# A change to a kernel

A Trainium2 kernel in Tile. Each change is traced through the code before it is run; then its result is given, and at the end why.

## The inputs

From the reference program:

~~~python
D_MODEL = 1024
BATCH = 1
SEQ = 512
DEPTH = 2
GRID_W = 64
CTX_LEN = 256
N_EVEN = (DEPTH + 1) // 2
N_ODD = DEPTH // 2
S5_WIDTH = D_MODEL // 2
S5_GROUP = 16
S5_GROUPS = S5_WIDTH // S5_GROUP
S5_STATE = 64
NA_WIDTH = D_MODEL - S5_WIDTH
NA_HEAD_DIM = 64
NA_HEADS = NA_WIDTH // NA_HEAD_DIM
NA_WIN_R = 8
NA_WIN_C = 16
IN_WIDTH = S5_WIDTH + 3 * NA_WIDTH
MIX_WIDTH = S5_WIDTH + NA_WIDTH
D_FF = 4 * D_MODEL
N_MOD = 6
EPS = 1e-6
NEG_INF = -1e30
kernel_name = 'hybrid_s5_natten_fnet_dit_trunk'
_drawn_inputs = setup_inputs
def setup_inputs(seed: int = 0) -> dict:
    key = jax.random.key(seed)
    ks = jax.random.split(key, 24)
    f32 = jnp.float32
    def nrm(k, shape, std):
        return jax.random.normal(k, shape, f32) * std
    G, P, H = S5_GROUPS, S5_STATE, S5_GROUP
    x = nrm(ks[0], (BATCH, SEQ, D_MODEL), 1.0)
    c = nrm(ks[1], (BATCH, D_MODEL), 1.0)
    ctx = nrm(ks[2], (BATCH, CTX_LEN, D_MODEL), 1.0)
    c_ctx = nrm(ks[3], (D_MODEL,), 1.0)
    w_mod = nrm(ks[4], (DEPTH, D_MODEL, N_MOD * D_MODEL), 0.5 * D_MODEL ** -0.5)
    b_mod = nrm(ks[5], (DEPTH, N_MOD * D_MODEL), 0.02)
    norm_g = 1.0 + nrm(ks[6], (DEPTH, 4, D_MODEL), 0.05)
    w_in = nrm(ks[7], (N_EVEN, D_MODEL, IN_WIDTH), D_MODEL ** -0.5)
    w_out_even = nrm(ks[8], (N_EVEN, MIX_WIDTH, D_MODEL), MIX_WIDTH ** -0.5)
    s5_lam_re = -0.5 + nrm(ks[9], (N_EVEN, 2, G, P), 0.01)
    s5_lam_im = math.pi * jnp.arange(P, dtype=f32) + nrm(ks[10], (N_EVEN, 2, G, P), 0.01)
    s5_log_dt = jax.random.uniform(ks[11], (N_EVEN, 2, G), f32, minval=math.log(1e-3), maxval=math.log(1e-1))
    s5_b_re = nrm(ks[12], (N_EVEN, 2, G, P, H), (2.0 * H) ** -0.5)
    s5_b_im = nrm(ks[13], (N_EVEN, 2, G, P, H), (2.0 * H) ** -0.5)
    s5_c_re = nrm(ks[14], (N_EVEN, 2, G, H, P), (2.0 * P) ** -0.5)
    s5_c_im = nrm(ks[15], (N_EVEN, 2, G, H, P), (2.0 * P) ** -0.5)
    s5_d = nrm(ks[16], (N_EVEN, S5_WIDTH), 1.0)
    s5_w_glu = nrm(ks[17], (N_EVEN, S5_WIDTH, S5_WIDTH), S5_WIDTH ** -0.5)
    na_rpb = nrm(ks[18], (N_EVEN, NA_HEADS, 2 * NA_WIN_R - 1, 2 * NA_WIN_C - 1), 0.1)
    w_fourier = nrm(ks[19], (N_ODD, D_MODEL, D_MODEL), D_MODEL ** -0.5)
    w_ff1 = nrm(ks[20], (DEPTH, D_MODEL, D_FF), D_MODEL ** -0.5)
    w_ff2 = nrm(ks[21], (DEPTH, D_FF, D_MODEL), D_FF ** -0.5)
    return {'x': x, 'c': c, 'ctx': ctx, 'c_ctx': c_ctx, 'w_mod': w_mod, 'b_mod': b_mod, 'norm_g': norm_g,
            'w_in': w_in, 'w_out_even': w_out_even, 's5_lam_re': s5_lam_re, 's5_lam_im': s5_lam_im,
            's5_log_dt': s5_log_dt, 's5_b_re': s5_b_re, 's5_b_im': s5_b_im, 's5_c_re': s5_c_re,
            's5_c_im': s5_c_im, 's5_d': s5_d, 's5_w_glu': s5_w_glu, 'na_rpb': na_rpb,
            'w_fourier': w_fourier, 'w_ff1': w_ff1, 'w_ff2': w_ff2}
def setup_inputs(seed=0):
    import zlib
    import numpy as np
    out = dict(_drawn_inputs(seed))
    spreads = {}
    factors = {'s5_lam_re': 8.0,
     's5_b_re': 3.148,
     's5_b_im': 3.249,
     's5_c_re': 3.163,
     's5_c_im': 3.212,
     'na_rpb': 8.0}
    for name, (base, spread) in spreads.items():
        noise = np.random.default_rng([zlib.crc32(name.encode()), seed]).standard_normal(out[name].shape)
        drawn = base * np.exp(spread * noise) if base else spread * noise
        out[name] = __import__('jax').numpy.asarray(drawn.astype(out[name].dtype))
    for name, factor in factors.items():
        out[name] = (out[name] * factor).astype(out[name].dtype)
    return out
~~~

## The kernel

This version passes the check below. Parts that the changes do not touch are left out, as marked.

~~~python
import math
from contextlib import ExitStack
import concourse.bass as bass
import concourse.tile as tile
from concourse import mybir
F32 = mybir.dt.float32
F32R = mybir.dt.float32r
U32 = mybir.dt.uint32
I32 = mybir.dt.int32
AF = mybir.ActivationFunctionType
ALU = mybir.AluOpType
AX = mybir.AxisListType
PSUM = bass.MemoryType.PSUM
DRAM = bass.MemoryType.DRAM
D = 1024
S = 512
C = 256
FF = 4096
EPS = 1e-6
MULT, ADD, SUB, MAX, MIN = ALU.mult, ALU.add, ALU.subtract, ALU.max, ALU.min
MAGIC = 12582912.0
PI_LO = 3.1415925
TURN = 4294966784.0
# ... lines 24 to 28 left out
class Weights:
    SIZE = 2056
    def __init__(self, nc, raws, pairs):
        self.nc, self.pools = nc, {"wraw": raws, "whi": pairs, "wlo": pairs}
        self.n = {"wraw": 0, "whi": 0, "wlo": 0}
    def _tile(self, dt, tag, n0, n1):
        n = self.n[tag]
        self.n[tag] += 1
        pool = self.pools[tag][n % len(self.pools[tag])]
        t = pool.tile([128, self.SIZE], dt, tag=tag, name=f"{tag}{n}", bufs=self.pools[tag].count(pool))
        return t[:, 0:n0 * n1].rearrange("p (a b) -> p a b", a=n0)
    def raw(self, src, n0, n1):
        t = self._tile(F32, "wraw", n0, n1)
        if src is not None:
            self.nc.sync.dma_start(t, src)
        return t
    def slot(self, n0, n1):
        return self._tile(F32R, "whi", n0, n1), self._tile(F32R, "wlo", n0, n1)
    def split(self, t, n0, n1, pair=None):
        hi, lo = pair or self.slot(n0, n1)
        self.nc.scalar.copy(hi, t)
        self.nc.vector.tensor_tensor(lo, t, hi.bitcast(F32), SUB)
        return hi, lo
    def pair(self, src, n0, n1, pair=None):
        return self.split(self.raw(src, n0, n1), n0, n1, pair)
    def table(self, hi_lo, n0, n1):
        parts = self.slot(n0, n1)
        for t, src in zip(parts, hi_lo):
            self.nc.gpsimd.dma_start(t, src)
        return parts
def interleave(*gens):
    live = list(gens)
    while live:
        for g in list(live):
            for _ in range(g[1]):
                try:
                    next(g[0])
                except StopIteration:
                    live.remove(g)
                    break
def chain(*gens):
    for g in gens:
        yield from g
def trunk(tc, I, out, dump=None):
    nc = tc.nc
    V, A, P, T, SY = nc.vector, nc.scalar, nc.gpsimd, nc.tensor, nc.sync
    es = ExitStack()
    def pool(name, bufs=1, side=None, space=None):
        if space is DRAM:
            return tc.tile_pool(name=name, bufs=bufs, space=space)
        kw = {} if space is None else {"space": space}
        return tc.tile_pool(name=name, bufs=bufs, side=side, reuse_waits="tile", **kw)
    def mm3(ps, lh, ll, rh, rl, start, stop):
        T.matmul(ps, lh, rh, start=start, stop=False)
        T.matmul(ps, lh, rl, start=False, stop=False)
        T.matmul(ps, ll, rh, start=False, stop=stop)
    with es:
# ... lines 86 to 91 left out
        W = Weights(nc, [wp, wp], [wp, wp])
        def ps_mm(nm="mm"):
            return ps.tile([128, 512], F32, tag="mm", name=nm, bufs=6)
        def ps_t(nm="pt"):
            return ps.tile([128, 512], F32, tag="pt", name=nm, bufs=2)
        def big(tag, dt, nm, n=4096):
            return bigp.tile([128, n], dt, tag=tag, name=nm)
        sx = ExitStack()
        s5 = sx.enter_context(pool("s5", side="right"))
        K0 = s5.tile([128, 234], F32, name="K0")
# ... lines 102 to 105 left out
        ident = cst.tile([128, 128], F32, name="ident")
        A.dma_start(ident, I["ident"])
        ones = cst.tile([128, 128], F32, name="ones")
        P.memset(ones, 1.0)
        vec = cst.tile([128, 6, 8], F32, name="vec")
        A.dma_start(vec, I["vec"])
        mhalf = cst.tile([128, 1], F32, name="mhalf")
        P.memset(mhalf, -0.5)
        quart = s5.tile([128, 1], I32, name="quart")
        P.memset(quart, 1 << 30)
        nidx = s5.tile([128, 98], I32, name="nidx")
        cs = cst.tile([128, 8, 2], F32, name="cs")
        csr = s5.tile([128, 8, 4], F32R, name="csr")
        A.activation(cs, cT, AF.Tanh, scale=0.5)
# ... lines 120 to 123 left out
        def rstd(src, junk):
            ss = sml.tile([128, 1], F32, tag="ss", name="ss")
            A.activation(junk, src, AF.Square, accum_out=ss)
            ms = sml.tile([128, 1], F32, tag="ms", name="ms")
            P.tensor_scalar(ms, ss, 1.0 / D, EPS, MULT, ADD)
            r = sml.tile([128, 1], F32, tag="rstd", name="rstd")
            P.tensor_tensor(r, ms, mhalf, ALU.pow)
            return r
        def split_to(hi, lo, src):
            A.copy(hi, src)
            V.tensor_tensor(lo, src, hi.bitcast(F32), SUB)
        def gemv_sum(p, layer, slot, bias):
            acc = p.tile([128, D], F32, tag="gacc", name="gacc", bufs=1)
            if bias:
                P.memset(acc, 0.0)
                SY.dma_start(acc[0:1], I["b_mod"][layer:layer + 1, slot * D:(slot + 1) * D])
            for k2 in range(4):
                w = W.raw(I["w_mod"][layer, k2 * 256:(k2 + 1) * 256, slot * D:(slot + 1) * D]
                          .rearrange("(k p) n -> p k n", p=128), 2, D)
                for j in range(2):
                    cw = cs[:, 2 * k2 + j, 0:1]
                    if bias or k2 or j:
                        V.scalar_tensor_tensor(acc, w[:, j], cw, acc, MULT, ADD)
                    else:
                        V.tensor_scalar(acc, w[:, j], cw, None, MULT)
                yield
            return acc
        def gemv_row(p, layer, slot, dst, norm, plus):
            acc = yield from gemv_sum(p, layer, slot, True)
            SY.dma_start(dst, I["norm_g"][layer, norm:norm + 1].to_broadcast([128, D]))
            for hf in range(2):
                pg = ps_t("grow")
                cols = slice(hf * 512, hf * 512 + 512)
                T.matmul(pg, ones, acc[:, cols], start=True, stop=True)
                if plus:
                    V.scalar_tensor_tensor(dst[:, cols], pg, 1.0, dst[:, cols], ADD, MULT)
                else:
                    V.tensor_tensor(dst[:, cols], pg, dst[:, cols], MULT)
            yield
        def gemv_cols(p, layer, slot, dst, b, g):
            acc = yield from gemv_sum(p, layer, slot, False)
            pg = ps_t("gcol")
            for k in range(8):
                T.matmul(pg[:, 2 * k:2 * k + 2], acc[:, k * 128:k * 128 + 128], ones[:, 0:2], start=True, stop=True)
            if g is None:
                V.tensor_tensor(dst, pg[:, 0:16:2], vec[:, b], ADD)
            else:
                V.scalar_tensor_tensor(dst, pg[:, 0:16:2], 1.0, vec[:, b], ADD, ADD)
                V.tensor_tensor(dst, dst, vec[:, g], MULT)
            yield
# ... lines 174 to 176 left out
        XY = s5.tile([128, 2, 64, 9], F32, name="XY")
        FK = s5.tile([128, 2, 64, 8], F32, name="FK")
        Fi = s5.tile([128, 32], I32, name="Fi")
        lam8 = s5.tile([128, 32], F32, name="lam8")
        dT = s5.tile([16, 32], F32, name="dT")
        def win(i):
            return W.pair(I["w_in"][0, :, i * 256:(i + 1) * 256].rearrange("(k p) n -> p k n", p=128), 8, 256)
        def proj(dst, wh, wl, xh, xl):
            for k in range(8):
                mm3(dst, wh[:, k], wl[:, k], xh[:, k], xl[:, k], k == 0, k == 7)
# ... lines 187 to 190 left out
        def load_mod(k):
            wm = wmp.tile([128, 8, 2, 128], F32, tag="wm", name="wm")
            for s_, slot in enumerate((1, 0)):
                SY.dma_start(wm[:, :, s_], I["w_mod"][0, :, slot * D + k * 128: slot * D + (k + 1) * 128]
                             .rearrange("(k p) n -> p k n", p=128))
            return wm
        wms = {0: load_mod(0)}
        xt = []
        for t in range(6):
            src = I["xP"][t * 128:(t + 1) * 128] if t < 4 else I["ctx"][(t - 4) * 128:(t - 3) * 128]
            x_ = st1.tile([128, D], F32, name=f"xt{t}")
            (A if t % 2 else SY).dma_start(x_, src)
            xt.append(x_)
        wms[1] = load_mod(1)
        def cmul(dre, dim_, src, bre, bim, t1, t2):
            V.tensor_tensor(t1, src, bre, MULT)
            V.tensor_tensor(t2, src, bim, MULT)
            V.tensor_tensor(dre, t1[:, 0], t2[:, 1], SUB)
            V.tensor_tensor(dim_, t1[:, 1], t2[:, 0], ADD)
        with pool("s5t", side="right") as st:
            def small(nm, n=64):
                return st.tile([128, n], F32, name=nm)
            A.dma_start(dT, I["s5d"])
            A.dma_start(nidx, I["nidx"])
            xs, xn, xp = small("xs"), small("xn"), small("xp")
            def exp_small(dst, src):
                V.tensor_scalar(xs, src, 88.0, -87.0, MIN, MAX)
                V.tensor_scalar(xn, xs, 1.0 / math.log(2.0), MAGIC, MULT, ADD)
                V.tensor_scalar(xn, xn, MAGIC, None, SUB)
                V.scalar_tensor_tensor(xs, xn, -LN2A, xs, MULT, ADD)
                V.scalar_tensor_tensor(xs, xn, -LN2B, xs, MULT, ADD)
                V.tensor_scalar(xp, xs, 1.0 / 5040.0, None, MULT)
                for f in (720.0, 120.0, 24.0, 6.0, 2.0, 1.0):
                    V.scalar_tensor_tensor(xp, xp, 1.0 / f, xs, ADD, MULT)
                V.tensor_scalar(xn, xn, 8388608.0 + 127.0, None, ADD)
                V.tensor_scalar(xn.bitcast(U32), xn.bitcast(U32), 23, None, ALU.logical_shift_left)
                V.scalar_tensor_tensor(dst, xp, 1.0, xn, ADD, MULT)
# ... lines 228 to 255 left out
            pw = st.tile([128, 2, 64, 9], F32, name="pw")
# ... lines 257 to 260 left out
            t1 = st.tile([128, 2, 64, 8], F32, name="ct1")
            t2 = st.tile([128, 2, 64, 8], F32, name="ct2")
# ... lines 263 to 284 left out
            fx = st.tile([128, 2, 64], F32, name="fx")
# ... lines 286 to 293 left out
        su = drp.tile([S, 8, 98], F32, name="su")
        kd = drp.tile([8, 16, 4, 240], F32, name="kd")
        Ac = s5.tile([128, 8, 2], F32, name="Ac")
        Bc = s5.tile([128, 8, 2], F32, name="Bc")
        P.tensor_scalar(bm1, bm1, 1.0, 1.0, MULT, ADD)
        wu = [win(0), win(1)]
        for t in range(6):
            j = zp.tile([128, D], mybir.dt.bfloat16, tag="sq", name="sq", bufs=1)
            V.tensor_scalar(xt[t], xt[t], rstd(xt[t], j), None, MULT)
        pul = [ps_mm("pul") for _ in range(4)]
        def mod_cols(k):
            wm = wms.pop(k)
            wmh = wmp.tile([128, 8, 256], F32R, tag="wmh", name="wmh")
            wml = wmp.tile([128, 8, 256], F32R, tag="wml", name="wml")
# ... lines 308 to 316 left out
            gr = zp.tile([4, 256], F32, tag="gr", name="gr")
# ... lines 318 to 322 left out
        def x_cols(k):
            for i, (hi, lo, t0, n) in enumerate(((lh, ll, 0, 4), (ch, cl, 4, 2))):
                pt = ps_t("ptx")[:, 0:n * 128]
                for j in range(n):
                    T.transpose(pt[:, j * 128:j * 128 + 128], xt[t0 + j][:, k * 128:(k + 1) * 128], ident)
                z = zp.tile([128, 512], F32, tag="z", name="z")[:, 0:n * 128]
                A.activation(hi[:, k], pt, AF.Identity, bias=Bc[:, k, i:i + 1], scale=Ac[:, k, i:i + 1])
                A.activation(z, hi[:, k].bitcast(F32), AF.Identity, bias=Bc[:, k, i:i + 1], scale=-1.0)
                V.scalar_tensor_tensor(lo[:, k], pt, Ac[:, k, i:i + 1], z, MULT, ADD)
# ... lines 332 to 345 left out
        gh = gp.tile([128, 4, S], F32, name="gh")
        qT = gp.tile([128, 4, S], F32, name="qT")
        kT = gp.tile([128, 4, S], F32, name="kT")
        kcT = gp.tile([128, 4, C], F32, name="kcT")
        vl = gp.tile([128, 5, 512], F32, name="vl")
        vc = gp.tile([128, 2, 512], F32, name="vc")
        s5b = sx.enter_context(pool("s5b", side="right"))
        for mt in range(4):
            uT = s5b.tile([128, 8, 98], F32, tag=f"t{1 + mt % 2}", name="uT")
# ... lines 355 to 399 left out
        def s5_params(b):
            g0 = b * 4
            BC = s5b.tile([128, 4, 2, 4, 16], F32, tag="BC", name="BC")
            for hf in range(2):
                SY.dma_start(BC[hf * 64:hf * 64 + 64], I["s5bc"][:, b])
            R = s5b.tile([128, 2, 4, 98], I32, tag="R", name="R", bufs=2)
# ... lines 406 to 410 left out
            Q = s5b.tile([128, 2, 4, 16, 8], F32, tag="Q", name="Q")
            CA = s5b.tile([128, 2, 4, 9, 16], F32, tag="CA", name="CA", bufs=2)
            for d in range(2):
                tmp = s5b.tile([128, 576], F32, tag="qt", name="qt")[:, 0:512].rearrange("p (g h s) -> p g h s", g=4, h=16)
# ... lines 415 to 422 left out
            Qt = s5b.tile([128, 4, 2, 2, 64], F32, tag="Qt", name="Qt", bufs=2)
# ... lines 424 to 429 left out
            for d in range(2):
                tmp = s5b.tile([128, 576], F32, tag="qt", name="qt").rearrange("p (g e h) -> p g e h", g=4, e=9)
# ... lines 432 to 439 left out
            for g2 in range(2):
                kp = ps_t("kp")[0:16].rearrange("p (j d e h) -> p j d e h", j=2, d=2, e=8)
                Kh = s5b.tile([16, 2, 15, 16], F32, tag="Kh", name="Kh")
                dd = s5b.tile([16, 2, 16], F32, tag="dd", name="dd")
# ... lines 444 to 455 left out
            M = s5b.tile([128, 4, 128], F32, tag="M", name="M")
# ... lines 457 to 461 left out
        def s5_scan(b):
# ... lines 463 to 465 left out
            U = s5b.tile([128, 4, 98], F32, tag="U", name="U", bufs=2)
            SY.dma_start(U, su[g0 * 16:g0 * 16 + 64].rearrange("(g h) i j -> (h i) g j", g=4))
            dl = s5b.tile([128, 4, 66], F32, tag="dl", name="dl")
            dc = s5b.tile([128, 4, 32], F32, tag="dc", name="dc")
# ... lines 470 to 478 left out
            t1 = s5b.tile([128, 2, 4, 98], F32, tag="t1", name="t1")
            t2 = s5b.tile([128, 2, 4, 98], F32, tag="t2", name="t2")
# ... lines 481 to 484 left out
            zl = s5b.tile([128, 2, 4, 66], F32, tag="zl", name="zl")
            zc = s5b.tile([128, 2, 4, 32], F32, tag="zc", name="zc")
# ... lines 487 to 490 left out
            def scan(z, dec):
                zf, df = z.rearrange("p c g n -> p c (g n)"), dec.rearrange("p g n -> p (g n)")
                for c in range(2):
                    V.tensor_tensor_scan(zf[0:64, c], df[0:64], zf[0:64, c], 0.0, MULT, ADD)
                    V.tensor_tensor_scan(zf[64:128, c, ::-1], df[64:128, ::-1], zf[64:128, c, ::-1], 0.0, MULT, ADD)
# ... lines 496 to 500 left out
            t1 = s5b.tile([128, 2, 4, 66], F32, tag="t1", name="t1")
            t2 = s5b.tile([128, 2, 4, 66], F32, tag="t2", name="t2")
# ... lines 503 to 505 left out
            St = s5b.tile([128, 2, 4, 64], F32, tag="St", name="St")
# ... lines 507 to 516 left out
            if b % 2 == 0:
                s5_scan.y8 = s5b.tile([64, 8, 128], F32, tag="y8", name="y8")
# ... lines 519 to 529 left out
        def s5_gen():
            for b in range(8):
                yield from s5_scan(b)
                if b + 2 < 8:
                    yield from s5_params(b + 2)
# ... lines 535 to 537 left out
        wd = drp.tile([8, 5, 8, 15, 8], F32, name="wd")
# ... lines 539 to 550 left out
        def row(tag, nm):
            return rowp.tile([128, D], F32, tag=tag, name=nm)
        G1 = row("ra", "G1")
        A2, B2, A4, B4 = (rowp.tile([128, 8], F32, name=n) for n in ("A2", "B2", "A4", "B4"))
        mixx = ExitStack()
        mixp = mixx.enter_context(pool("mixp", side="right"))
        mh = mixp.tile([128, 8, S], F32R, name="mh")
        ml = mixp.tile([128, 8, S], F32R, name="ml")
        nab = mx.enter_context(pool("nab"))
        RM = big("acc", F32, "RM")
# ... lines 561 to 570 left out
        bias = []
# ... lines 572 to 579 left out
        def na_gen():
# ... lines 581 to 592 left out
            def scores(i):
# ... lines 594 to 596 left out
                if h == 0:
                    sums[ct] = sml.tile([128, 8], F32, tag="sm", name="sm")
# ... lines 599 to 604 left out
                nm = sml.tile([128, 1], F32, tag="nm", name="nm")
                V.tensor_reduce(nm, sc[:, 0:w], AX.X, MAX, negate=True)
                A.activation(pes[i % 3][:, 0:w], sc[:, 0:w], AF.Exp, bias=nm, accum_out=sums[ct][:, h:h + 1])
            def turn(i):
                pt = ps_t("ptp").rearrange("p (j n) -> p j n", j=4)
                for j, (o, _, _) in enumerate(cts[i // 8][3]):
                    T.transpose(pt[:, j], pes[i % 3][:, o:o + 128], ident)
                A.copy(pTs[i % 2], pt)
            def values(i):
                ct, h = divmod(i, 8)
                if h == 0:
                    outs[ct] = ps_mm("po").rearrange("p (h d) -> p h d", h=8)
                for j, (_, kn, vv) in enumerate(cts[ct][3]):
                    T.matmul(outs[ct][:, h], pTs[i % 2][0:kn, j], vv[:, h * 64:h * 64 + 64], start=(j == 0), stop=(j == 3))
                if h == 7:
                    rs = sml.tile([128, 8], F32, tag="rs", name="rs")
                    V.reciprocal(rs, sums[ct])
                    V.tensor_tensor(ots.rearrange("p (h d) -> p h d", h=8), outs[ct],
                                    rs[:, :, None].to_broadcast([128, 8, 64]), MULT)
            def to_mix(ct):
                pt = ps_t("pto").rearrange("p (j n) -> p j n", j=4)
                for j in range(4):
                    T.transpose(pt[:, j], ots[:, j * 128:j * 128 + 128], ident)
                split_to(mh[:, 4:8, ct * 128:ct * 128 + 128], ml[:, 4:8, ct * 128:ct * 128 + 128], pt)
            for i in range(38):
                if i < 32:
# ... lines 631 to 638 left out
        def glu_gen():
            gHL = big("acc", F32R, "gHL").rearrange("p (c k n) -> p c k n", c=2, k=4)
            gH, gL = gHL[:, 0], gHL[:, 1]
            for k in range(4):
                e1 = nab.tile([128, 512], F32, tag="e1", name="e1")
# ... lines 644 to 647 left out
                V.tensor_tensor(e1, e1, y, MULT)
                A.activation(e2, e1, AF.Tanh, scale=math.sqrt(2.0 / math.pi))
                V.scalar_tensor_tensor(y, e2, 1.0, y, ADD, MULT)
                A.activation(y, y, AF.Copy, scale=0.25)
                split_to(gH[:, k], gL[:, k], y)
                yield
            wh, wl = W.pair(I["w_glu"].rearrange("(k p) n -> p k n", p=128), 4, 512)
            yield
            for m in range(4):
# ... lines 657 to 660 left out
                tz = nab.tile([128, 512], F32, tag="e1", name="tz")
                A.activation(tz, pz, AF.Tanh)
                V.scalar_tensor_tensor(tz, tz, 1.0, gh[:, m], ADD, MULT)
                split_to(mh[:, m], ml[:, m], tz)
                yield
        def wout(i, pair=None):
            hf, kk = divmod(i, 2)
            return W.pair(I["w_out"][kk * 512:kk * 512 + 512, hf * 512:hf * 512 + 512]
                          .rearrange("(k p) n -> p k n", p=128), 4, 512, pair)
        wo = {}
        def side_gen():
            yield from gemv_row(nab, 0, 2, G1, 1, False)
            yield from gemv_cols(nab, 0, 4, A2, 0, 4)
            yield from gemv_cols(nab, 0, 3, B2, 1, None)
            for i in range(3):
                wo[i] = wout(i)
                yield
# ... lines 678 to 683 left out
        h = hp.tile([128, 4, D], F32, name="h")
        wkp = es.enter_context(pool("wkp"))
        def wide(nm):
            return wkp.tile([128, D], F32, tag="rt", name=nm, bufs=3)
        def residual(t, src, G):
            tm = wide("tm")
            V.scalar_tensor_tensor(tm, src, rstd(src, tm), G, MULT, MULT)
            V.tensor_tensor(h[:, t], h[:, t], tm, ADD)
        def normed(t):
            m = wide("m")
            V.tensor_scalar(m, h[:, t], rstd(h[:, t], m), None, MULT)
            return m
        def halves(t):
            return t.rearrange("p (c n) -> p c n", c=2)[:, :, 0:2048].rearrange("p c (k n) -> p c k n", k=8)
        def to_cols(i, ns, Ac, Bc, hi, lo):
            for k0 in range(0, 8, 2):
                pt = ps_t("ptn").rearrange("p (j n) -> p j n", j=2)
                for j in range(2):
                    k = k0 + j
                    for t in range(2):
                        T.transpose(pt[:, j, t * 128:t * 128 + 128], ns[2 * i + t][:, k * 128:(k + 1) * 128], ident)
                for j in range(2):
                    k = k0 + j
                    z = wkp.tile([128, 512], F32, tag="z", name="z", bufs=2)[:, 0:256]
                    A.activation(hi[:, i, k], pt[:, j], AF.Identity, bias=Bc[:, k:k + 1], scale=Ac[:, k:k + 1])
                    A.activation(z, hi[:, i, k].bitcast(F32), AF.Identity, bias=Bc[:, k:k + 1], scale=-1.0)
                    V.scalar_tensor_tensor(lo[:, i, k], pt[:, j], Ac[:, k:k + 1], z, MULT, ADD)
        def acc_tile(name):
            return big("acc", F32, name).rearrange("p (t d) -> p t d", t=4)
        acts = None
        def act_tile(nm):
            return acts.tile([128, 514], F32R, tag="ah", name=nm + "h", bufs=6), \
                acts.tile([128, 514], F32R, tag="al", name=nm + "l", bufs=6)
        def small_tile(dt, nm):
            return acts.tile([128, 512], dt, tag="rl", name=nm, bufs=2)
        def load1(layer, c):
            return W.pair(I["w_ff1"][layer, :, c * 256:(c + 1) * 256].rearrange("(k p) n -> p k n", p=128), 8, 256)
        def load2(layer, p_, hf):
            return W.pair(I["w_ff2"][layer, p_ * 512:(p_ + 1) * 512, hf * 512:(hf + 1) * 512]
                          .rearrange("(k p) n -> p k n", p=128), 4, 512)
        om = acc_tile("om")
        f0 = [big(t, F32R, "f0" + t, 4104) for t in ("fh", "fl")]
        wox = ExitStack()
        woe = wox.enter_context(pool("woe"))
        wo[3] = wout(3, [woe.tile([128, 4, 512], F32R, name=n) for n in ("woh", "wol")])
        def wout_mm(t, hf):
            pt = ps_mm("po")
            for k in range(8):
                wh, wl = wo[2 * hf + k // 4]
                tk = slice(t * 128, t * 128 + 128)
                mm3(pt, mh[:, k, tk], ml[:, k, tk], wh[:, k % 4], wl[:, k % 4], k == 0, k == 7)
            A.copy(om[:, t, hf * 512:hf * 512 + 512], pt)
        fh, fl = halves(f0[0]), halves(f0[1])
        ns = {}
        w1 = {}
        for t in range(4):
            SY.dma_start(h[:, t], I["xP"][t * 128:(t + 1) * 128])
        for t, hf in ((0, 0), (1, 0), (0, 1), (1, 1), (2, 0), (2, 1), (3, 0), (3, 1)):
            wout_mm(t, hf)
            if hf:
                residual(t, om[:, t], G1)
                ns[t] = normed(t)
                if t == 1:
                    to_cols(0, ns, A2, B2, fh, fl)
            if (t, hf) == (3, 0):
                w1[0] = load1(0, 0)
# ... lines 750 to 753 left out
        A1r = rw.tile([128, D], F32, name="A1r")
        G2 = rw.tile([128, D], F32, tag="rb", name="G2")
        G3 = row("ra", "G3")
        if dump:
            dump("h0a", h)
        def mlp(layer, fh, fl, w1, G, late, extra, done, tail):
            acc = acc_tile("facc")
            act = {}
            def ff1(f, half=None):
                c = f // 2
                if c not in w1:
                    w1[c] = load1(layer, c)
                wh, wl = w1[c]
                c0 = (f % 2) * 128
                n0, n1 = (0, S) if half is None else (half * 256, half * 256 + 256)
                hv_ = slice(0, 2) if half is None else slice(half, half + 1)
                pf = ps_mm("pf")[:, 0:n1 - n0]
                po = pf.rearrange("p (c n) -> p c n", n=256)
                for k in range(8):
                    mm3(po, wh[:, k, c0:c0 + 128], wl[:, k, c0:c0 + 128], fh[:, hv_, k], fl[:, hv_, k], k == 0, k == 7)
                if f not in act:
                    act[f] = act_tile("a")
                ah, al = act[f]
                rl = small_tile(F32, "rl")[:, 0:n1 - n0]
                A.activation(rl, pf, AF.Relu)
                A.activation(ah[:, n0:n1], rl, AF.Square)
                V.tensor_tensor(rl, rl, rl, MULT)
                V.tensor_tensor(al[:, n0:n1], rl, ah[:, n0:n1].bitcast(F32), SUB)
            def ff2(p_):
                ws = [load2(layer, p_, hf) for hf in range(2)]
                order = [(hf, t) for hf in range(2) for t in range(4)]
                if p_ == 7:
                    tail()
                    order = [(hf, t) for t in range(4) for hf in range(2)]
                for hf, t in order:
                    pt = ps_t("pff") if p_ == 7 and t else ps_mm("pff")
                    for j in range(4):
                        ah, al = act[p_ * 4 + j]
                        tk = slice(t * 128, t * 128 + 128)
                        mm3(pt, ah[:, tk], al[:, tk], ws[hf][0][:, j], ws[hf][1][:, j], j == 0, j == 3)
                    dst = acc[:, t, hf * 512:hf * 512 + 512]
                    if p_ == 0:
                        A.copy(dst, pt)
                    else:
                        V.tensor_tensor(dst, dst, pt, ADD)
                    if p_ == 7 and hf == 1:
                        residual(t, acc[:, t], G)
                        done(t)
            for f in range(4):
                ff1(f, 0)
                if f == 1:
                    late()
            for f in range(4):
                ff1(f, 1)
            for p_ in range(8):
                if p_ < 7:
                    ff1(4 * p_ + 4)
                ff2(p_)
                for _ in range(5):
                    next(extra, None)
                if p_ < 7:
                    for f in range(3):
                        ff1(4 * p_ + 5 + f)
            for _ in extra:
                pass
        hd = drp.tile([S, D], F32, name="hd")
        hr = drp.tile([255, D], F32, name="hr")
        hv = hd.rearrange("(r c i) d -> c r i d", c=8, i=8)
        alt = rw.tile([1, 258], F32R, name="alt")
        zero = rw.tile([1, 512], F32R, name="zero")
        x256 = rw.tile([128, 2, 4], F32R, name="x256")
        Bq = rw.tile([128, 5], F32, name="Bq")
        fo = {}
        def tables():
            al = wkp.tile([128, 512], F32, tag="z", name="al", bufs=2)[0:1, 0:258]
            SY.dma_start(al, I["alt"])
            A.copy(alt, al)
            zf = wkp.tile([128, 512], F32, tag="z", name="zf", bufs=2)[0:1]
            P.memset(zf, 0.0)
            A.copy(zero, zf)
            fo["S"] = W.table([I["tabS"][c].rearrange("(k p) n -> p k n", p=128) for c in range(2)], 4, 514)
            fo["f"] = [big(t, F32R, "f1" + t, 4104) for t in ("fh", "fl")]
        def fold_cols(q, E, m):
            V.tensor_tensor(E[:, 1:512], m[:, 1:512], m[:, 1023:512:-1], ADD)
            for i, op in enumerate((ADD, SUB)):
                V.tensor_tensor(q[:, i, 1:256], E[:, 1:256], E[:, 511:256:-1], op)
                V.tensor_tensor(q[:, i, 0:1], m[:, 0:1], m[:, 512:513], op)
        def gemv_fold(p):
            acc = yield from gemv_sum(p, 1, 0, True)
            q, E = wide("qb").rearrange("p (c n) -> p c n", c=4), wide("Eb")
            fold_cols(q, E, acc)
            pg = ps_t("gfold")
            for e in range(4):
                T.matmul(pg[:, 2 * e:2 * e + 2], q[:, e // 2, (e % 2) * 128:(e % 2) * 128 + 128], ones[:, 0:2],
                         start=True, stop=True)
            A.activation(Bq[:, 0:4], pg[:, 0:8:2], AF.Copy, scale=math.sqrt(512.0))
            T.matmul(pg[0:1, 8:10], E[:, 256:257], ones[:, 0:2], start=True, stop=True)
            A.activation(Bq[0:1, 4:5], pg[0:1, 8:9], AF.Copy, scale=math.sqrt(512.0))
            yield
        def fold(t):
            for b in range(2):
                SY.dma_start(hv[2 * t + b], h[b * 64:b * 64 + 64, t])
            m = wide("m")
            V.scalar_tensor_tensor(m, h[:, t], rstd(h[:, t], m), A1r, MULT, MULT)
            eo = wide("eo").rearrange("p (c n) -> p c n", c=2)
            q = wide("q4").rearrange("p (i n) -> p i n", i=4)
            fold_cols(q, eo[:, 0], m)
            V.tensor_tensor(eo[:, 1, 1:512], m[:, 1:512], m[:, 1023:512:-1], SUB)
            for i, op in enumerate((ADD, SUB)):
                V.tensor_tensor(q[:, 2 + i, 1:256], eo[:, 1, 1:256], eo[:, 1, 511:256:-1], op)
            A.copy(q[:, 2, 0:1], eo[:, 1, 256:257])
            P.memset(q[:, 3, 0:1], 0.0)
            split_to(x256[:, 0, t:t + 1], x256[:, 1, t:t + 1], eo[:, 0, 256:257])
            cw = slice(t * 1024, t * 1024 + 1024)
            split_to(fo["f"][0][:, cw], fo["f"][1][:, cw], q.rearrange("p i n -> p (i n)"))
        def stage1(t):
            Th, Tl = fo["S"]
            if t == 0:
                fo["P"] = [ps_mm("pst") for _ in range(5)]
                for p_ in fo["P"]:
                    T.matmul(p_, zero[:, 0:128], zero, start=True, stop=False)
            ps4, nq = fo["P"][0:4], fo["P"][4]
            def tr(dst, l, c0, c1):
                T.matmul(dst, l[0], Th[:, t, c0:c1], start=False, stop=False)
                T.matmul(dst, l[0], Tl[:, t, c0:c1], start=False, stop=False)
                T.matmul(dst, l[1], Th[:, t, c0:c1], start=False, stop=False)
            for e in range(8):
                l = [f[:, t * 1024 + e * 128:t * 1024 + e * 128 + 128] for f in fo["f"]]
                tr(ps4[e // 2][:, (e % 2) * 256:(e % 2) * 256 + 256], l, *((2, 258) if e < 4 else (258, 514)))
                if e < 4:
                    tr(nq[:, 264 + 2 * e:266 + 2 * e], l, 0, 2)
            tr(nq[0:1, 0:258], [x256[:, c, t:t + 1] for c in range(2)], 0, 258)
            if t == 3:
                for p_ in fo["P"]:
                    T.matmul(p_, zero[:, 0:128], zero, start=False, stop=True)
        def done0(t):
            if t:
                stage1(t - 1)
            fold(t)
        mlp(0, fh, fl, w1, G2, lambda: to_cols(1, ns, A2, B2, fh, fl), chain(
            gemv_row(rw, 0, 5, G2, 3, False), gemv_row(rw, 1, 1, A1r, 0, True), gemv_fold(rw),
            gemv_row(rw, 1, 2, G3, 1, False), gemv_cols(rw, 1, 4, A4, 2, 5), gemv_cols(rw, 1, 3, B4, 3, None)),
            done0, tables)
        if dump:
            dump("h0b", h)
        SY.dma_start(hr.rearrange("t (o d) -> o t d", o=2), hd[257:512].rearrange("t (o d) -> o t d", o=2)[:, ::-1])
        stage1(3)
        WF = I["w_fourier"]
        wq = {}
        def stack3(src, o, hs, ls):
            n = src.shape[1]
            f = wkp.tile([128, 512], F32, tag="z", name="s3", bufs=2)
            P.memset(f[0:65], 0.0)
            rh = small_tile(F32R, "rh")[0:1, 0:n]
            A.copy(rh, src)
            for r in hs:
                A.copy(f[r:r + 1, 0:n], rh.bitcast(F32))
            for r in ls:
                V.tensor_tensor(f[r:r + 1, 0:n], src, rh.bitcast(F32), SUB)
            A.copy(o, f[0:65, 0:n])
        def mapw(q, pair=None):
# ... lines 915 to 922 left out
            P.memset(wv[0:1, 0], 0.0)
            hi, lo = pair or W.slot(8, 256)
            ws = wide("ws").rearrange("p (k n) -> p k n", k=4)
            V.tensor_tensor(ws, wr, wv, ADD)
            split_to(hi[:, 0:4], lo[:, 0:4], ws)
            V.tensor_tensor(wr, wr, wv, SUB)
            P.memset(wr[0:1, 0], 0.0)
            split_to(hi[:, 4:8], lo[:, 4:8], wr)
            w5 = small_tile(F32, "w5")[0:1, 0:256]
            SY.dma_start(w5, WF[512:513, cols])
            wn = rw.tile([65, 256], F32R, tag="wn", name="wn", bufs=4)
            stack3(w5, wn, (0, 64), (32,))
            wq[q] = hi, lo, wn
        fo["D"] = W.table([I["tabD"][c].rearrange("(k p) n -> p k n", p=128) for c in range(2)], 2, 1026)
        mapw(0)
        ps4, nq = fo["P"][0:4], fo["P"][4]
        PE_ = [f[:, 0:1032].rearrange("p (e n) -> p e n", e=4) for f in fo["f"]]
        PS_ = [f[:, 1032:2056].rearrange("p (e n) -> p e n", e=4) for f in fo["f"]]
        for i in range(2):
            pe = ps4[i].rearrange("p (e n) -> p e n", e=2)
            V.tensor_tensor(pe[:, :, 0], pe[:, :, 0], Bq[:, 2 * i:2 * i + 2], ADD)
            split_to(PE_[0][:, 2 * i:2 * i + 2, 2:258], PE_[1][:, 2 * i:2 * i + 2, 2:258], pe)
        split_to(PE_[0][:, :, 0:2], PE_[1][:, :, 0:2], nq[:, 264:272].rearrange("p (e n) -> p e n", e=4))
        V.tensor_tensor(nq[0:1, 2:3], nq[0:1, 2:3], Bq[0:1, 4:5], ADD)
        p2 = [a[0:1, 0:258] for a in act_tile("p2")]
        split_to(p2[0], p2[1], nq[0:1, 0:258])
        for i in range(2):
            split_to(PS_[0][:, 2 * i:2 * i + 2], PS_[1][:, 2 * i:2 * i + 2],
                     ps4[2 + i].rearrange("p (e n) -> p e n", e=2))
        mapw(1, [f[:, 2056:4104].rearrange("p (k n) -> p k n", k=8) for f in fo["f"]])
        Th, Tl = fo["D"]
        def feat(dst, X, e0, c0, n, row):
            for k in range(2):
                mm3(dst, Th[:, k, c0:c0 + n], Tl[:, k, c0:c0 + n], X[0][:, e0 + k], X[1][:, e0 + k],
                    k == 0, k == 1 and not row)
            if row:
                T.matmul(dst, alt[:, c0:c0 + n], p2[0], start=False, stop=False)
                T.matmul(dst, alt[:, c0:c0 + n], p2[1], start=False, stop=True)
        AB = []
        for m_ in range(4):
            ah, al = act_tile("ab")
            even, c = m_ < 2, (m_ % 2) * 128
            pa = ps_mm("pa")[:, 0:258]
            feat(pa, PE_, 0 if even else 2, c if even else 258 + c, 128, even)
            split_to(ah[:, 0:258], al[:, 0:258], pa)
            pa = ps_mm("pa")[:, 0:256]
            feat(pa, PS_, 2 if even else 0, (770 if even else 514) + c, 128, False)
            split_to(ah[:, 258:514], al[:, 258:514], pa)
            AB.append((ah, al))
        pn = ps_mm("pn")[0:1, 0:258]
        feat(pn, PE_, 0, 256, 1, True)
        ny = rw.tile([65, 258], F32R, name="ny")
# ... lines 975 to 981 left out
        SY.dma_start(h[:, 3], hr[127:255])
        oa = acc_tile("oa")
        def stage3(q, j):
            hi, lo, wn = wq[q]
            cols = slice(q * 256, q * 256 + 256)
            ka = slice(2 + j * 128, 130 + j * 128)
            kb = slice(258 + j * 128, 386 + j * 128)
            def cospart(dst, ks):
                for m_ in range(4):
                    mm3(dst, AB[m_][0][:, ks], AB[m_][1][:, ks], hi[:, m_], lo[:, m_], m_ == 0, False)
                T.matmul(dst, ny[:, ks], wn, start=False, stop=True)
            pq = ps_mm("pq")
            for m_ in range(4):
                mm3(pq[:, 0:256], AB[m_][0][:, kb], AB[m_][1][:, kb], hi[:, 4 + m_], lo[:, 4 + m_], m_ == 0, m_ == 3)
            qs = wkp.tile([128, 512], F32, tag="z", name="qs", bufs=2)[:, 0:256]
            A.copy(qs, pq[:, 0:256])
            pp = ps_mm("pp")
            cospart(pp[:, 0:256], ka)
            V.scalar_tensor_tensor(oa[:, 2 * j, cols], qs, -1.0, pp[:, 0:256], MULT, ADD)
            V.tensor_tensor(oa[:, 2 * j + 1, cols], qs, pp[:, 0:256], ADD)
            if j == 0:
                p2 = ps_mm("p2")[0:2, 0:256]
                cospart(p2, slice(0, 2))
                A.copy(oa[0:1, 1, cols], p2[0:1])
        fh, fl = halves(fo["f"][0]), halves(fo["f"][1])
        ns, w1 = {}, {}
        for q in range(4):
            stage3(q, 0)
        for q in range(4):
            stage3(q, 1)
            if q == 0:
                w1[0] = load1(1, 0)
            if q < 2:
                residual(q, oa[:, q], G3)
                ns[q] = normed(q)
            if q == 1:
                to_cols(0, ns, A4, B4, fh, fl)
        for t in range(2, 4):
            residual(t, oa[:, t], G3)
            ns[t] = normed(t)
        if dump:
            dump("h1a", h)
        def put(t):
            SY.dma_start(out[t * 128:t * 128 + 128], h[:, t])
        G4 = rw.tile([128, D], F32, tag="rb", name="G4")
        mlp(1, fh, fl, w1, G4, lambda: to_cols(1, ns, A4, B4, fh, fl), gemv_row(rw, 1, 5, G4, 3, False), put, lambda: None)
def prepare(i):
    import numpy as np
# ... lines 1030 to 1043 left out
    k0[:, 40:104] = np.tile(i["s5_lam_re"][0].reshape(64, 64).T, (2, 1))
    k0[:, 104:168] = np.tile(i["s5_lam_im"][0].reshape(64, 64).T, (2, 1))
    k0[:, 168:232] = i["s5_log_dt"][0].reshape(1, 64)
    k0[0:4, 232:234] = np.tile(np.eye(2), (2, 1))
# ... lines 1048 to 1062 left out
    mk = np.zeros((128, 3, 256), np.float32)
    for v, ct in enumerate((0, 1, 3)):
        q, k = cq.reshape(-1, 1) + 16 * ct, ck.reshape(1, -1) + 16 * ct
        c0 = np.clip(q - 8, 0, 48)
# ... lines 1067 to 1071 left out
    def two_parts(t):
        t = t.astype(np.float32)
        m, e = np.frexp(t)
        hi = np.ldexp(np.rint(m * 4096.0) / 4096.0, e).astype(np.float32)
        return np.stack([hi, t - hi])
    def angle(p, q, n):
        return 2 * np.pi * ((p[:, None] * q[None]) % n) / n
# ... lines 1079 to 1100 left out
def kernel(**inputs):
# ... lines 1102 to 1106 left out
    aps = {k: nc.dram_tensor(k, v.shape, mybir.dt.from_np(v.dtype), kind="ExternalInput").ap()
           for k, v in arrays.items()}
    out = nc.dram_tensor("out", (S, D), F32, kind="ExternalOutput").ap()
# ... lines 1110 to 1121 left out
~~~

## The check

Each version is built for the chip and then run in the instruction-level simulator with its race detector on. The run must end, and the outputs must be finite and agree with the reference within bounds. A version can fail by a data race, a semaphore race, a deadlock, NaN or inf, wrong values, a read of memory that it has not written, or a refusal by the build. The simulator fills memory that was never written with NaN and refuses most reads of bytes that still belong to an earlier tile. Tile gives a tile its slot at its first write; tiles of one tag take their slots in the order in which the code first writes them, while other ready work may be reordered; a deadlock over slots is found when the kernel is built.

## Change 1, to the kernel above

~~~diff
--- before.py
+++ after.py
@@ -686,9 +686,9 @@
         def wide(nm):
             return wkp.tile([128, D], F32, tag="rt", name=nm, bufs=3)
         def residual(t, src, G):
-            tm = wide("tm")
-            V.scalar_tensor_tensor(tm, src, rstd(src, tm), G, MULT, MULT)
-            V.tensor_tensor(h[:, t], h[:, t], tm, ADD)
+            junk = wkp.tile([128, 512], F32, tag="z", name="sq", bufs=2).bitcast(mybir.dt.bfloat16)
+            V.scalar_tensor_tensor(src, src, rstd(src, junk), G, MULT, MULT)
+            V.tensor_tensor(h[:, t], h[:, t], src, ADD)
         def normed(t):
             m = wide("m")
             V.tensor_scalar(m, h[:, t], rstd(h[:, t], m), None, MULT)
@@ -704,10 +704,15 @@
                         T.transpose(pt[:, j, t * 128:t * 128 + 128], ns[2 * i + t][:, k * 128:(k + 1) * 128], ident)
                 for j in range(2):
                     k = k0 + j
+                    a, b = Ac[:, k:k + 1], Bc[:, k:k + 1]
                     z = wkp.tile([128, 512], F32, tag="z", name="z", bufs=2)[:, 0:256]
-                    A.activation(hi[:, i, k], pt[:, j], AF.Identity, bias=Bc[:, k:k + 1], scale=Ac[:, k:k + 1])
-                    A.activation(z, hi[:, i, k].bitcast(F32), AF.Identity, bias=Bc[:, k:k + 1], scale=-1.0)
-                    V.scalar_tensor_tensor(lo[:, i, k], pt[:, j], Ac[:, k:k + 1], z, MULT, ADD)
+                    if j:
+                        V.tensor_scalar(z, pt[:, j], a, b, MULT, ADD)
+                        split_to(hi[:, i, k], lo[:, i, k], z)
+                    else:
+                        A.activation(hi[:, i, k], pt[:, j], AF.Identity, bias=b, scale=a)
+                        A.activation(z, hi[:, i, k].bitcast(F32), AF.Identity, bias=b, scale=-1.0)
+                        V.scalar_tensor_tensor(lo[:, i, k], pt[:, j], a, z, MULT, ADD)
         def acc_tile(name):
             return big("acc", F32, name).rearrange("p (t d) -> p t d", t=4)
         acts = None
@@ -833,18 +838,20 @@
             A.copy(zero, zf)
             fo["S"] = W.table([I["tabS"][c].rearrange("(k p) n -> p k n", p=128) for c in range(2)], 4, 514)
             fo["f"] = [big(t, F32R, "f1" + t, 4104) for t in ("fh", "fl")]
-        def fold_cols(q, E, m):
+        def fold_cols(E, m):
             V.tensor_tensor(E[:, 1:512], m[:, 1:512], m[:, 1023:512:-1], ADD)
-            for i, op in enumerate((ADD, SUB)):
-                V.tensor_tensor(q[:, i, 1:256], E[:, 1:256], E[:, 511:256:-1], op)
-                V.tensor_tensor(q[:, i, 0:1], m[:, 0:1], m[:, 512:513], op)
+        def fold_again(E, m):
+            for i, op in ((1, SUB), (0, ADD)):
+                V.tensor_tensor(m[:, i * 256 + 1:i * 256 + 256], E[:, 1:256], E[:, 511:256:-1], op)
+                V.tensor_tensor(m[:, i * 256:i * 256 + 1], m[:, 0:1], m[:, 512:513], op)
         def gemv_fold(p):
             acc = yield from gemv_sum(p, 1, 0, True)
-            q, E = wide("qb").rearrange("p (c n) -> p c n", c=4), wide("Eb")
-            fold_cols(q, E, acc)
+            E = wide("Eb")
+            fold_cols(E, acc)
+            fold_again(E, acc)
             pg = ps_t("gfold")
             for e in range(4):
-                T.matmul(pg[:, 2 * e:2 * e + 2], q[:, e // 2, (e % 2) * 128:(e % 2) * 128 + 128], ones[:, 0:2],
+                T.matmul(pg[:, 2 * e:2 * e + 2], acc[:, e * 128:e * 128 + 128], ones[:, 0:2],
                          start=True, stop=True)
             A.activation(Bq[:, 0:4], pg[:, 0:8:2], AF.Copy, scale=math.sqrt(512.0))
             T.matmul(pg[0:1, 8:10], E[:, 256:257], ones[:, 0:2], start=True, stop=True)
@@ -856,16 +863,16 @@
             m = wide("m")
             V.scalar_tensor_tensor(m, h[:, t], rstd(h[:, t], m), A1r, MULT, MULT)
             eo = wide("eo").rearrange("p (c n) -> p c n", c=2)
-            q = wide("q4").rearrange("p (i n) -> p i n", i=4)
-            fold_cols(q, eo[:, 0], m)
+            fold_cols(eo[:, 0], m)
             V.tensor_tensor(eo[:, 1, 1:512], m[:, 1:512], m[:, 1023:512:-1], SUB)
-            for i, op in enumerate((ADD, SUB)):
-                V.tensor_tensor(q[:, 2 + i, 1:256], eo[:, 1, 1:256], eo[:, 1, 511:256:-1], op)
-            A.copy(q[:, 2, 0:1], eo[:, 1, 256:257])
-            P.memset(q[:, 3, 0:1], 0.0)
+            fold_again(eo[:, 0], m)
+            for i, op in ((2, ADD), (3, SUB)):
+                V.tensor_tensor(m[:, i * 256 + 1:i * 256 + 256], eo[:, 1, 1:256], eo[:, 1, 511:256:-1], op)
+            A.copy(m[:, 512:513], eo[:, 1, 256:257])
+            P.memset(m[:, 768:769], 0.0)
             split_to(x256[:, 0, t:t + 1], x256[:, 1, t:t + 1], eo[:, 0, 256:257])
             cw = slice(t * 1024, t * 1024 + 1024)
-            split_to(fo["f"][0][:, cw], fo["f"][1][:, cw], q.rearrange("p i n -> p (i n)"))
+            split_to(fo["f"][0][:, cw], fo["f"][1][:, cw], m)
         def stage1(t):
             Th, Tl = fo["S"]
             if t == 0:
@@ -887,9 +894,10 @@
                 for p_ in fo["P"]:
                     T.matmul(p_, zero[:, 0:128], zero, start=False, stop=True)
         def done0(t):
+            if t > 1:
+                stage1(t - 2)
             if t:
-                stage1(t - 1)
-            fold(t)
+                fold(t - 1)
         mlp(0, fh, fl, w1, G2, lambda: to_cols(1, ns, A2, B2, fh, fl), chain(
             gemv_row(rw, 0, 5, G2, 3, False), gemv_row(rw, 1, 1, A1r, 0, True), gemv_fold(rw),
             gemv_row(rw, 1, 2, G3, 1, False), gemv_cols(rw, 1, 4, A4, 2, 5), gemv_cols(rw, 1, 3, B4, 3, None)),
@@ -897,6 +905,8 @@
         if dump:
             dump("h0b", h)
         SY.dma_start(hr.rearrange("t (o d) -> o t d", o=2), hd[257:512].rearrange("t (o d) -> o t d", o=2)[:, ::-1])
+        fold(3)
+        stage1(2)
         stage1(3)
         WF = I["w_fourier"]
         wq = {}
@@ -1013,11 +1023,12 @@
                 w1[0] = load1(1, 0)
             if q < 2:
                 residual(q, oa[:, q], G3)
-                ns[q] = normed(q)
-            if q == 1:
-                to_cols(0, ns, A4, B4, fh, fl)
+            else:
+                ns[q - 2] = normed(q - 2)
+        residual(2, oa[:, 2], G3)
+        to_cols(0, ns, A4, B4, fh, fl)
+        residual(3, oa[:, 3], G3)
         for t in range(2, 4):
-            residual(t, oa[:, t], G3)
             ns[t] = normed(t)
         if dump:
             dump("h1a", h)
~~~

### Trace

**Step 1. The diff in order.**
- `residual`: the `tm` tile (tag `rt`) goes. The junk is now a `z` slot viewed as bf16. The scaled product is written back into `src`, an `acc` tile.
- `to_cols`: for `j == 1`, VectorE computes `z` from PSUM and `split_to` makes hi and lo. `j == 0` is as before.
- `fold_cols` / `fold_again`: the second fold now writes into `m` and no longer into `q`.
- `gemv_fold`: `qb` goes, and the matmuls read `acc`.
- `fold`: `q4` goes, and all four quarters are placed in `m`.
- `done0`: `fold` lags by one tile and `stage1` by two.
- After `mlp(0, ...)`: `fold(3)` and `stage1(2)` are added below the `hr` DMA.
- Last stage: `residual`, `normed` and `to_cols(0, ...)` are reordered.

**Step 2. The bf16 junk.** Does the view fit? The tile has 512 × 4 = 2048 bytes per partition, and as bf16 that is 1024 elements, the width of `src`. `rstd` only writes the junk through `A.activation(junk, src, AF.Square, accum_out=ss)`, and the sum comes from the accumulator output, so narrow storage does not harm it. The slot is free after that one write. With two `z` slots there is no hold across calls.

**Step 3. In-place `src`.** `V.scalar_tensor_tensor(src, src, r, G, MULT, MULT)` reads and writes the same elements at the same positions. The Square read precedes it through `r`. In the first trunk `om[:, t]` has no later reader, and `acc[:, t]` at `p_ == 7` is complete once `hf == 1`. Nothing needs the old values.

**Step 4. `to_cols`, j = 1.** `z` is [128,256]. `V.tensor_scalar(z, pt[:, j], a, b, MULT, ADD)` has one PSUM tensor input and two fp32 pointer scalars of equal dtype, which is legal. `split_to` then writes hi from `z`, and lo as `z` minus hi. The sum hi + lo equals the fp32 affine value, so the rounding stays at fp32 level. `Ac` and `Bc` are the [128,8] tiles, already written.

**Step 5. `fold_again` aliasing.** Is `m[:, 0]` or `m[:, 512]` destroyed too soon? For i = 1 the writes are columns 257..511 and column 256, which is `m0 - m512`. For i = 0 they are 1..255, then column 0 as `m0 + m512`, after its last other use. The inputs for 1..255 and 257..511 come from `E`, already formed. Column 512 is not written here. In `fold`, `eo[:, 1, 1:512]` is computed from `m` before `fold_again`, so the odd part sees the original values. Afterwards columns 513..767 and 769..1023 come from `eo[:, 1]`, 512 from the copy and 768 from the memset. All 1024 columns are filled before `split_to(..., m)`. The reversed operand `511:256:-1` stops at 257, so the unwritten `E[:, 0]` is never read.

**Step 6. `gemv_fold`.** The old operand was `q[:, e // 2, (e % 2) * 128 ...]` with rows of 256, whose flat offset is `e * 128`. The new `acc[:, e * 128 ...]` matches for e = 0, 1, 2, 3. `E[:, 256:257]` remains intact for the odd row.

**Step 7. `done0` by trips.** `mlp` calls `done(t)` for t = 0..3 at `p_ == 7`.
- t = 0: nothing.
- t = 1: `fold(0)`.
- t = 2: `stage1(0)`, `fold(1)`.
- t = 3: `stage1(1)`, `fold(2)`.

After `mlp`, `fold(3)`, `stage1(2)` and `stage1(3)` follow. Each `stage1(t)` comes after its `fold(t)`, and the accumulation still opens at 0 and closes at 3. For PSUM, `stage1(0)` takes five of six `mm` slots; output tiles with t ≥ 1 use `ps_t`, so they do not compete. `fold` is the only printed writer of `x256` and of the first-use contents of `fo["f"]`, and it precedes the readers.

**Step 8. Who else depended on the time of `fold`?** It also holds `SY.dma_start(hv[2 * t + b], h[b * 64:b * 64 + 64, t])`, the store into the DRAM tile `hd`. With `hv = hd.rearrange("(r c i) d -> c r i d", c=8, i=8)`, index c covers rows 64r + 8c + (0..7). So `fold(0)`, `fold(1)` and `fold(2)` cover c = 0..5, rows 64r + 0..47. Rows 64r + 48..63 (c = 6, 7) come only from `fold(3)`.

The reader is `SY.dma_start(hr.rearrange(...), hd[257:512]...[:, ::-1])`. In the code after the change it stands above `fold(3)`. Before the change, `done0(3)` had called `fold(3)` inside `mlp`. The reader now takes rows 257..511, among them 304..319, 368..383, 432..447 and 496..511: 64 rows of 1024 floats that no instruction has written.

**Step 9. Could Tile's ordering save it?** Dependencies follow the traced order. The `hr` read is traced first, so the later store into c = 6 and 7 becomes a write after read, held behind the `hr` DMA. The order is therefore fixed the wrong way, and it is no race. No slot wait arises either. No other printed line fills those rows; the optional `dump("h0b", h)` receives `h`, not `hd`.

**Step 10. Where the bad bytes go.** The reversal gives hr[j] = hd[511 - j]. `SY.dma_start(h[:, 3], hr[127:255])` brings hd rows 384 down to 257 into `h[:, 3]`, including 383..368 and 319..304. `residual(3, ...)` and `normed(3)` consume them and `put(3)` would store the result. Unwritten bytes are NaN in the simulator. Lines 975 to 981 are left out, but the printed load of `h[:, 3]` is enough.

**Step 11. The last stage.** q = 0 and 1 run `residual`; q = 2 and 3 run `normed(0)` and `normed(1)`. Row block 2 of `oa` is complete after q = 3, before `residual(2, ...)`. `to_cols(0, ...)` reads `ns[0]` and `ns[1]`, both set. `ns[2]` and `ns[3]` then need two of three `rt` slots, and the two old ones are freed by that `to_cols`. No slot cycle appears.

**Step 12. Weighing.** The arithmetic, aliasing and slot changes hold. The one fault is the `hr` copy of 64 `hd` rows ahead of `fold(3)`, met on every schedule. The unwritten read comes first. The forecast is a read of memory never written, with NaN as the nearest other form of report.

Verdict before the run: it reads memory that it has not written, or goes out of bounds (chance of passing: 3 in 100).

### Result

The version produced NaN or inf.

~~~text
NonfiniteError: hd_3963 has 65536 nan elements, 25.098039215686274%
~~~

## Trying a fix

Step 8 found it. `hd_3963` is `hd`; the `hr` DMA reads 255 rows of 1024, or 261120 elements. Its 64 unwritten rows are 65536 elements, 25.098 %. A repair must put `fold(3)` before that read; `stage1(2)` and `stage1(3)` can stay below.

~~~diff
--- before.py
+++ after.py
@@ -905,6 +905,6 @@
         if dump:
             dump("h0b", h)
+        fold(3)
         SY.dma_start(hr.rearrange("t (o d) -> o t d", o=2), hd[257:512].rearrange("t (o d) -> o t d", o=2)[:, ::-1])
-        fold(3)
         stage1(2)
         stage1(3)
~~~

All four folds now store their rows of `hd` before the `hr` DMA is traced, so Tile makes that read wait for every store. Both `stage1` calls still follow their folds. `fold(3)` needs two of three `rt` slots and adds no tile. The remaining risk is in the later stage: the in-place `oa` or the changed rounding in `to_cols`, which the NaN may have hidden. The count of slots gives no sign of either. Chance of passing: 92 in 100.

The patched version passed the check.

The run confirms that the swap cures the fault, on the simulator; the patched version was not run on a chip. It also shows that the in-place `oa` and the changed rounding in `to_cols`, which the forecast held open, stay within the check's bounds. The swap of these two lines gives up no part of the change. The `hr` copy waits for the last stores, as it did before the change, and no other printed reader of `hd` stands ahead of a fold.

## Why change 1 failed

The deciding rule is that Tile takes its dependencies from the order in which accesses are traced: a read traced ahead of a store is not made to wait for it, and the store waits for the read instead. In the kernel before the change, `done0(3)` called `fold(3)` inside `mlp`, ahead of the copy, and that alone protected the read.

A chip would be harmed too: `hr` would take stale DRAM contents, and `hr[127:255]` goes into `h[:, 3]`. That is settled by the code and not run.

The trace in hindsight. The cause was found, but the form of the report was not. Steps 8 and 9 decided it and hold: they name the `hr` copy ahead of `fold(3)`, the 64 unwritten rows and the order that Tile then fixes. Step 12 missed where it says "The forecast is a read of memory never written": the check reported NaN, on `hd`, which the step held only as the nearest other form. The patched version keeps the in-place `residual`, the `j == 1` branch of `to_cols`, the folding inside `m` and the last stage's new order, and it passes, which settles those doubts for the simulator. No step named a second fault, and none showed. Lines 975 to 981 are left out, but the fault does not depend on them.

To carry over. When a call is delayed by an iteration and its last trip is moved behind a loop, list every store inside it, DRAM stores included, and check that each reader of what that last trip stores still comes below it.
